# A change to a kernel

A Trainium2 kernel in raw Bass. Each change is traced through the code before it is run; then its result is given, and at the end why.

## The inputs

From the reference program:

~~~python
D_MODEL = 1024
BATCH = 1
SEQ = 1024
DEPTH = 2
GRID_W = 64
HEAD_DIM = 64
N_BRANCH = 4
BRANCH_W = 256
Q_BLOCK = 128
ROPE_THETA = 10000.0
EPS = 1e-6
NEG_INF = -1e30
MLA_HEADS = 4
MLA_Q_LORA = 256
MLA_KV_LORA = 128
MLA_NOPE = 64
MLA_ROPE = 32
MLA_V = 64
GQA_HEADS = 4
GQA_KV_HEADS = 2
DIL_PATTERNS = ((128, 1), (512, 4), (2048, 16))
DIL_GROUPS = 3
DIL_HEADS = 4
WIN_HEADS = 4
WIN_KV_HEADS = 2
WIN_HALF = 128
WIN_BLOCK = 128
T5_BUCKETS = 32
T5_MAX_DIST = 1024
T5_HEADS = DIL_GROUPS * DIL_HEADS + WIN_HEADS
IN_WIDTHS = (
    MLA_Q_LORA, MLA_KV_LORA, MLA_ROPE,
    GQA_HEADS * HEAD_DIM, GQA_KV_HEADS * HEAD_DIM, GQA_KV_HEADS * HEAD_DIM,
    DIL_GROUPS * DIL_HEADS * HEAD_DIM, DIL_GROUPS * DIL_HEADS * HEAD_DIM, DIL_GROUPS * DIL_HEADS * HEAD_DIM,
    WIN_HEADS * HEAD_DIM, WIN_KV_HEADS * HEAD_DIM, WIN_KV_HEADS * HEAD_DIM,
    N_BRANCH * BRANCH_W,
    N_BRANCH * D_MODEL,
)
IN_WIDTH = sum(IN_WIDTHS)
_drawn_inputs = setup_inputs
def setup_inputs(seed: int = 0) -> dict:
    key = jax.random.key(seed)
    ks = jax.random.split(key, 16)
    f32 = jnp.float32
    def nrm(k, shape, scale):
        return jax.random.normal(k, shape, f32) * scale
    def gain(k, shape):
        return 1.0 + 0.05 * jax.random.normal(k, shape, f32)
    return {
        "x": nrm(ks[0], (BATCH, SEQ, D_MODEL), 1.0),
        "norm_g": gain(ks[1], (DEPTH, D_MODEL)),
        "w_in": nrm(ks[2], (DEPTH, D_MODEL, IN_WIDTH), D_MODEL ** -0.5),
        "mla_q_norm_g": gain(ks[3], (DEPTH, MLA_Q_LORA)),
        "mla_kv_norm_g": gain(ks[4], (DEPTH, MLA_KV_LORA)),
        "w_mla_q_up": nrm(ks[5], (DEPTH, MLA_Q_LORA, MLA_HEADS * (MLA_NOPE + MLA_ROPE)), MLA_Q_LORA ** -0.5),
        "w_mla_kv_up": nrm(ks[6], (DEPTH, MLA_KV_LORA, MLA_HEADS * (MLA_NOPE + MLA_V)), MLA_KV_LORA ** -0.5),
        "gqa_q_norm_g": gain(ks[7], (DEPTH, HEAD_DIM)),
        "gqa_k_norm_g": gain(ks[8], (DEPTH, HEAD_DIM)),
        "win_sink": nrm(ks[9], (DEPTH, WIN_HEADS), 0.5),
        "t5_table": nrm(ks[10], (T5_BUCKETS, T5_HEADS), 0.2),
        "w_branch": nrm(ks[11], (DEPTH, N_BRANCH, BRANCH_W, D_MODEL), BRANCH_W ** -0.5),
        "w_out": nrm(ks[12], (DEPTH, D_MODEL, D_MODEL), D_MODEL ** -0.5),
        "final_norm_g": gain(ks[13], (D_MODEL,)),
    }
def setup_inputs(seed=0):
    import zlib
    import numpy as np
    out = dict(_drawn_inputs(seed))
    spreads = {}
    factors = {'norm_g': 6.371,
     'mla_q_norm_g': 8.0,
     'mla_kv_norm_g': 8.0,
     'gqa_q_norm_g': 8.0,
     'gqa_k_norm_g': 8.0,
     'win_sink': 8.0,
     't5_table': 4.069}
    for name, (base, spread) in spreads.items():
        noise = np.random.default_rng([zlib.crc32(name.encode()), seed]).standard_normal(out[name].shape)
        drawn = base * np.exp(spread * noise) if base else spread * noise
        out[name] = jnp.asarray(drawn.astype(out[name].dtype))
    for name, factor in factors.items():
        out[name] = (out[name] * factor).astype(out[name].dtype)
    return out
~~~

## The kernel

This version passes the check below. Parts that the changes do not touch are left out, as marked.

~~~python
from contextlib import ExitStack
import numpy as np
import concourse.bass as bass
from concourse import mybir
F32 = mybir.dt.float32
F32R = mybir.dt.float32r
ALU = mybir.AluOpType
ACT = mybir.ActivationFunctionType
AX = mybir.AxisListType
P = 128
S = 1024
D = 1024
DEPTH = 2
ST = S // P
KC = D // P
HALF = 512
NB = 4
BW = 256
BC = BW // P
HD = 64
HEADS = 4
EPS = 1e-6
# ... lines 23 to 25 left out
A_Q, A_KV, A_KR = 256, 128, 32
A_W = A_Q + A_KV + A_KR
# ... lines 28 to 58 left out
    for kind, ((half, dilation), stride) in enumerate(zip(PATTERNS + ((WIN, 1),), STRIDES + (1,))):
# ... lines 60 to 85 left out
    def settle(self):
        self.eng.wait_ge(self.sem, self.n)
def build(nc, x, norm_g, w_in, q_norm_g, kv_norm_g, w_q_up, w_kv_up, gqa_q_g, gqa_k_g, win_sink,
          t5_table, w_branch, w_out, final_g, c_onehot, c_mask, c_rope_a, c_rope_b, c_ident,
          out):
    with ExitStack() as ctx:
        def sb(name, shape, dt=F32):
            return ctx.enter_context(nc.sbuf_tensor(name, shape, dt))
# ... lines 94 to 103 left out
        xh = sb("xh", [P, KC, S], F32R)
        xl = sb("xl", [P, KC, S], F32R)
# ... lines 106 to 108 left out
        acc_m = acc[:, :].rearrange("p (k s) -> p k s", k=KC)
        ak_high, ak_rest = (acc_split[:, o:o + 4 * S].rearrange("p (h s) -> p h s", h=HEADS) for o in (0, 4 * S))
        rows_split = lent("rows_split", [P, 12 * P])
# ... lines 112 to 116 left out
        yh = sb("yh", [P, BC, S], F32R)
        toep_rows = lent("toep_rows", [HEADS, 4, TOEP], F32)
        yl = sb("yl", [P, BC, S], F32R)
# ... lines 120 to 126 left out
        gs_split = lent("gs_split", [P, BC, S])
        gs = sb("gs", [P, BC, S])
# ... lines 129 to 133 left out
        araw = att[:, 4096 - ST * A_W:].rearrange("p (t c) -> p t c", t=ST)
# ... lines 135 to 139 left out
        pt_split = lent("pt_split", [P, 2 * HALF])
# ... lines 141 to 146 left out
        bk_stack = sb("bk_stack", [P, 2, 2, S], F32R)
# ... lines 148 to 158 left out
        A_RING = 4
# ... lines 160 to 170 left out
        halfpow = sb("halfpow", [P, 64])
        stat = sb("stat", [P, 64])
        var = sb("var", [P, 64])
        rstd = sb("rstd", [P, 64])
        cst = sb("cst", [P, 4, 2, REC])
        U_MAX = 32
        mx = sb("mx", [P, U_MAX])
        nm = sb("nm", [P, U_MAX])
        ssum = sb("ssum", [P, U_MAX])
# ... lines 180 to 187 stand in the diff
        prob_flat = prob[:, :, :].rearrange("p b n -> p (b n)")
        pt_flat = ptsb[:, :, :].rearrange("p b n -> p (b n)")
        onehot = gs[0:T5_BUCKETS, :, :].rearrange("b c s -> b (c s)").rearrange("b (k o) -> b k o", k=4)
# ... lines 191 to 209 left out
        pair_out = pt_flat[:, 0:4 * P].rearrange("p (b n) -> p b n", b=2)
        xg = att[:, 0:2 * S].rearrange("p (b k t) -> p b k t", b=2, k=KC)
# ... lines 212 to 217 stand in the diff
        consts_in = sem("consts_in")
        ident_in = sem("ident_in")
# ... lines 220 to 238 left out
        var_set = each_layer("var_set")
        rstd_set = each_layer("rstd_set")
# ... lines 241 to 243 left out
        xh_set = each_layer("xh_set")
        xl_set = each_layer("xl_set")
# ... lines 246 to 251 left out
        silu_done = each_layer("silu_done")
        t_ready = each_layer("t_ready")
        t_freed_dve = each_layer("t_freed_dve")
# ... lines 255 to 257 left out
        cq_set = each_layer("cq_set")
# ... lines 259 to 265 left out
        lg_ready = each_layer("lg_ready")
# ... lines 267 to 275 left out
        yn_set = each_layer("yn_set")
# ... lines 277 to 280 left out
        yh_set = each_layer("yh_set")
        yl_set = each_layer("yl_set")
        mg_ready = each_layer("mg_ready")
        sig_set = each_layer("sig_set")
        mg_done = each_layer("mg_done")
        gates_done = each_layer("gates_done")
        gates_ahead = each_layer("gates_ahead")
# ... lines 288 to 290 left out
        dve_chain = sem("dve_chain")
# ... lines 292 to 299 left out
        tiles = []
# ... lines 301 to 303 left out
        tgroups = []
# ... lines 305 to 309 left out
        def wait_tbank(eng, g, l):
            if g >= 2:
                who, n = tgroups[g - 2]
                eng.wait_ge((t_freed_dve if who == "dve" else t_freed_act)[l], n)
        units = []
# ... lines 315 to 334 left out
        branches = []
        for n in range(NB):
# ... lines 337 to 365 left out
            elif n == 2:
                for g, r in enumerate(STRIDES):
                    L = S // r
# ... lines 369 to 446 left out
        def plan_units(u0, u1, y_by_tile, passes=()):
# ... lines 448 to 550 left out
        def freed(l, f):
            signal, count = fill_freed_at[f]
            return signal[l], count
# ... lines 554 to 558 left out
        def inc(ins, signal, n=1):
            ins.then_inc(signal, n)
# ... lines 561 to 680 left out
                    for t in p["tiles"]:
# ... lines 682 to 714 left out
        def _(pe):
# ... lines 716 to 721 left out
            for l in range(DEPTH):
# ... lines 723 to 730 left out
                def by_channel(dst, t, half, ks=range(KC), act=None):
                    toks = slice(half * HALF, (half + 1) * HALF)
                    ah, al = act or (xh, xl)
# ... lines 734 to 737 left out
                def window_tokens(w, r):
                    c, k0, m = w
                    lo = c + r * k0
                    return vT[:, lo:lo + r * (m - 1) + 1:r]
                def wait_fill(f):
                    if fill_bank[f] in fill_bank[:f]:
                        before = f - 1 - fill_bank[:f][::-1].index(fill_bank[f])
                        pe.wait_ge(*freed(l, before))
# ... lines 746 to 748 left out
                def one_product(dst, t, half, m, ks=range(KC), act=None):
                    i, form = divmod(m, 3)
                    k = ks[i]
                    toks = slice(half * HALF, (half + 1) * HALF)
                    w = (wh, wh, wl)[form][:, t % 2, k, :]
                    ah, al = act or (xh, xl)
# ... lines 755 to 766 left out
                def value_transposes(p, v):
                    g, idx, rows = p["v_groups"][v]
                    if v == 0:
                        pe.wait_ge(*freed(l, p["fill"] + (5 if "g" in p else 7)))
# ... lines 771 to 776 left out
                def wait_operands(p):
                    if "g" not in p:
                        pe.wait_ge(t_freed_act[l], tgroups[p["v_groups"][-1][0]][1])
                    pe.wait_ge(*freed(l, p["fill"] + (3 if "g" in p else 5)))
                    pe.wait_ge(stack_twice[l], 4 * fill_copy[p["fill"] + 1][2])
                    if p is branches[2]["passes"][0]:
                        pe.wait_ge(*freed(l, p["fill"] + 5))
                def merge_part(m0, m1):
                    mms = 3 * WSLOT
                    for m in range(m0, m1):
                        h, i = divmod(m, mms)
                        t = branches[2]["merge_tiles"][h // 2]
                        count = 4 * KC + h
                        if i == 0:
                            pe.wait_ge(w_split[l], t + 1)
                            if h:
                                pe.wait_ge(sig_set[l], count)
                        if i == FILL_MMS and h:
                            pe.wait_ge(mg_done[l], count)
                        if i < FILL_MMS:
                            one_product(ps[:, 2, :], t, h % 2, i)
                        else:
                            ins = one_product(ps[:, 3, :], t, h % 2, i - FILL_MMS, range(KC, WSLOT), (yh, yl))
                            if i == mms - 1:
                                inc(ins, mg_ready[l])
                def tok_step(t, kk, st, bank, w):
# ... lines 803 to 809 stand in the diff
                        pe.matmul(dst, ah, bl, start=False, stop=False, skip_group_check=True)
                        ins = pe.matmul(dst, al, bh, start=False, stop=last, skip_group_check=True)
                    return ins
                def tok_product(tt, w, enter, ready, banks=range(ST), ahead=0, kks_ahead=2):
# ... lines 814 to 831 left out
                def tok_ahead(st):
                    if l:
                        pe.wait_ge(out_added[l - 1], ST + 4 + st + 1)
                    pe.wait_ge(xl_set[l], st + 1)
                    for kk in range(2):
                        pe.wait_ge(w_split[l], tok_a[kk] + 1)
# ... lines 838 to 871 left out
                def values(s, u0):
# ... lines 873 to 878 left out
                    for g, chunks in u["groups"]:
                        who, count = tgroups[g]
                        pe.wait_ge(t_freed_dve[l] if who == "dve" else t_freed_act[l], count)
# ... lines 882 to 899 left out
                def dense_attention(b):
                    u0, u1 = b["span"]
                    y = iter(b["y"])
                    for s, begun, paired, tiles_of in dense_steps(b):
                        for st in tiles_of(s - 6):
# ... lines 905 to 910 stand in the diff
                        if paired(s - 4):
                            pair = (s - 4) // 2
                            pe.wait_ge(pair_emptied[l], pair + 1)
                            for e, v in enumerate(pair_units(pair)):
# ... lines 915 to 918 left out
                        if paired(s - 3):
# ... lines 920 to 922 left out
                            pe.wait_ge(t_freed_dve[l], tgroups[u["groups"][-1][0]][1])
# ... lines 924 to 946 left out
                def enter_a(kk, st):
                    if kk == 0:
                        pe.wait_ge(xl_set[l], st + 1)
                tok_product(tok_a, A_W, enter_a, tok_ready[l], A_BANKS, AHEAD)
                merged = 0
                for b in branches:
# ... lines 953 to 958 left out
                    for i, t in enumerate(b["gate_tiles"] if n == 1 else []):
                        pe.wait_ge(w_split[l], t + 1)
                        for half in range(2):
                            pe.wait_ge(mg_done[l], merged - 3 + 2 * i + half)
                            fill(f + 2 * i + half, t, half)
                    if n == 3:
                        def dilated_y(half):
                            pe.wait_ge(yn_set[l], half + 1)
                            for st in range(half * 4, half * 4 + 4):
                                y_transposes(branches[2]["y"][st], yc[:, half, st % 4, :])
                        for j, t in enumerate(p["tiles"]):
# ... lines 970 to 978 left out
                    for j, t in enumerate(p["tiles"]):
# ... lines 980 to 982 left out
                        for half in range(2):
                            if n == 2 and j < 2:
                                pe.wait_ge(mg_done[l], merged - 3 + 2 * j + half)
                            fill(f + 2 * j + half, t, half)
                    if n == 3:
                        for i, t in enumerate(b["gate_tiles"]):
                            pe.wait_ge(w_split[l], t + 1)
                            for half in range(2):
                                fill(b["gate_fill"] + 2 * i + half, t, half)
# ... lines 992 to 998 stand in the diff
                            fills_part(b["gate_fill"], b["gate_tiles"], PREP_PART * s, PREP_PART * (s + 1))
                            if s < ST:
                                g = b["prep"]["cq", s]
                                pe.wait_ge(cq_set[l], s + 1)
# ... lines 1003 to 1007 left out
                            if 0 <= s - 1 < ST:
                                i = s - 1
                                pe.wait_ge(t_freed_dve[l], tgroups[b["prep"]["cq", i]][1])
# ... lines 1011 to 1030 left out
                    if n < 2:
                        if n == 0:
# ... lines 1033 to 1039 stand in the diff
                            pe.wait_ge(yl_set[l], 2 * 3)
                    if n < 2:
                        dense_attention(b)
                    y = iter(b["y"])
                    ring = units[u0]["ring"]
                    lt, lv, ly = lags(u0)
                    keys_tile = branches[3]["passes"][0]["tiles"][:1]
                    if n >= 2:
                        for s in range(u0, u1 + ly):
                            k, i = divmod(s - u0, 16)
                            if s < u1:
                                if n == 2 and k and i == 0:
                                    wait_operands(b["passes"][k])
# ... lines 1053 to 1058 stand in the diff
                                values(s - lv, u0)
                            if u0 <= s - lt < u1:
# ... lines 1061 to 1068 left out
                                    fills_part(b["gate_fill"], b["gate_tiles"] + keys_tile, GATE_PART * i, GATE_PART * (i + 1))
                            if n == 2 and s >= u1:
                                m = GATE_PART * 16 + TAIL_PART * (s - u1)
                                fills_part(b["gate_fill"], b["gate_tiles"] + keys_tile, m, m + TAIL_PART)
# ... lines 1073 to 1087 left out
                    if n == 3:
                        pe.wait_ge(mg_done[l], merged)
                    pe.wait_ge(exp_done[l], b["passes"][-1]["units"][1])
                    last_y = b["y"][-1]
                    pe.wait_ge(t_freed_dve[l], tgroups[last_y][1])
# ... lines 1093 to 1097 left out
                    for i, t in enumerate(b["merge_tiles"]):
                        pe.wait_ge(w_split[l], t + 1)
                        for half in range(2):
                            if merged % 16 >= 4:
                                pe.wait_ge(mg_done[l], merged - 3)
# ... lines 1103 to 1106 left out
                            if i == 0:
                                pe.wait_ge(yl_set[l], 2 * n + half + 1)
                            if merged % 16 >= 2:
                                pe.wait_ge(mg_done[l], merged - 1)
# ... lines 1111 to 1121 left out
                def enter_out(kk, st):
                    if kk == 0 and st not in (4, 5):
                        pe.wait_ge(mg_done[l], merged + (st - 3 if st < 4 else st - 7))
                    if st == 0:
                        pe.wait_ge(xl_set[l], ST + 2 * kk + 2)
                tok_product(out_tiles[:4], HALF, enter_out, out_ready[l])
                for st in range(ST):
                    bank = 4 + st % 4
                    pe.wait_ge(out_added[l], bank + 1 if st < 4 else ST + st - 3)
                    toks = slice(st * P, (st + 1) * P)
                    for kk in range(4):
# ... lines 1133 to 1139 stand in the diff
                            ins = pe.matmul(ps[:, bank, :], al, bh, start=False, stop=kk == 3 and k == 1)
                    inc(ins, out_ready[l])
# ... lines 1142 to 1144 left out
        def _(act):
# ... lines 1146 to 1162 left out
            chain = Chain(act, act_chain)
            rows_normed(0)
            for l in range(DEPTH):
# ... lines 1166 to 1208 left out
                def empty_fill(p, j, n):
# ... lines 1210 to 1213 left out
                    bank = ps[:, fill_bank[f], :]
# ... lines 1215 to 1218 left out
                    for e in range(2):
                        own = slice(e * HD, (e + 1) * HD)
                        high = stack_at(p, kind, j, e)[0]
                        inc(act.activation(place(high[own, :]), seen(bank[own, :]), ACT.Copy,
                                           scale=-SCALE if kind == "q" else 1.0), stack_high[l])
                def empty_values(p, v, n):
                    g, idx, rows = p["v_groups"][v]
# ... lines 1226 to 1233 stand in the diff
                def silu_sigmoid(b, j):
                    f = b["gate_fill"] + j
                    c, half = divmod(j, 2)
                    if b["n"] == 3:
                        act.wait_ge(yl_set[l], 2 * 2 + half + 1)
                    act.wait_ge(fill_ready[l], f + 1)
                    inc(act.activation(gs[:, c, half * HALF:(half + 1) * HALF], ps[:, fill_bank[f], :],
# ... lines 1241 to 1250 stand in the diff
                for b in branches:
                    n = b["n"]
                    if n in (1, 2):
                        act.wait_ge(mg_done[l], merged)
                    if n == 1:
                        for j in range(2 * BC):
                            silu_sigmoid(b, j)
                    p = b["passes"][0]
                    if n == 2:
# ... lines 1260 to 1265 stand in the diff
                        for j in range(2):
# ... lines 1267 to 1271 left out
                    if n == 0:
                        for s in range(1, ST + 4):
# ... lines 1274 to 1289 left out
                            if 0 <= s - 3 < ST:
# ... lines 1291 to 1294 left out
                                toks = slice(i * P, (i + 1) * P)
# ... lines 1296 to 1303 left out
                    lt, lv, ly = lags(u0)
                    if n < 2:
# ... lines 1306 to 1310 left out
                        for s, begun, paired, _ in dense_steps(b):
# ... lines 1312 to 1315 left out
                            if paired(s - 3):
                                pair = (s - 3) // 2
                                act.wait_ge(pair_ready[l], pair + 1)
                                if pair >= 2:
                                    act.wait_ge(pv_done[l], 2 * pair - 2)
# ... lines 1321 to 1349 left out
                                for j in range(2 * len(after["tiles"])):
                                    if i == emptied_in(j):
                                        empty_fill(after, j, n)
                    if n == 2:
                        act.wait_ge(lg_ready[l], u1)
                        for j in range(2):
                            empty_fill(branches[3]["passes"][0], j, 3)
                        for half in range(2):
                            act.wait_ge(dil_diff[l], half + 1)
                            inc(act.activation(d_exp, d_arg, ACT.Exp), dil_exp[l])
                            act.wait_ge(yn_set[l], 1)
                            for j in range(2 + 2 * half, 4 + 2 * half):
                                empty_fill(branches[3]["passes"][0], j, 3)
# ... lines 1363 to 1381 stand in the diff
                            for g, high in zip(branches[1]["prep"][st], (bq_stack, bk_stack[:, :, 0, :])):
                                act.wait_ge(t_ready[l], g + 1)
                                c = high.shape[1]
# ... lines 1385 to 1391 stand in the diff
        def _(dve):
            dve.memset(halfpow[:, :], -0.5).then_inc(halfpow_set, 1)
            dve.wait_ge(consts_in, 16 * 3)
            dve.tensor_scalar(table, table, -1.0, None, ALU.mult).then_inc(table_negated, 1)
            dve.wait_ge(toep_made, 4)
            dve.tensor_tensor(toep_rows[:, :, :], ps[0:HEADS, 0:4, :], maskrow[:, :, :], ALU.add).then_inc(toep_masked, 1)
            dve.wait_ge(ident_in, 16)
            dve.tensor_tensor(fold[:, :], ident[:, 0:HD], ident[:, HD:2 * HD], ALU.add).then_inc(fold_set, 1)
            def row_gains(m, st):
# ... lines 1401 to 1403 left out
                if st >= 2:
                    dve.wait_ge(xh_set[m], st - 1)
                    dve.wait_ge(xl_set[m], st - 1)
# ... lines 1407 to 1413 left out
            def row_rests(m, st):
                toks = slice(st * P, (st + 1) * P)
                dve.wait_ge(xh_set[m], st + 1)
# ... lines 1417 to 1426 left out
            chain = Chain(dve, dve_chain)
# ... lines 1428 to 1434 left out
            for l in range(DEPTH):
                def step(ins):
                    chain.add(ins)
                    chain.settle()
# ... lines 1439 to 1450 stand in the diff
                    if u["who"] == "act":
# ... lines 1452 to 1460 left out
                    if s - u["ring"] >= u0:
                        dve.wait_ge(t_ready[l], units[s - u["ring"]]["groups"][-1][0] + 1)
# ... lines 1463 to 1493 left out
                    inc(dve.tensor_scalar(yn[:, u["st"] % 2, h * HD:(h + 1) * HD], u["o"],
                                          rs[:, s % U_MAX:s % U_MAX + 1], None, ALU.mult), o_freed_dve[l])
                def gated(g, st):
                    toks = slice(st * P, (st + 1) * P)
# ... lines 1498 to 1501 left out
                for st in range(ST):
# ... lines 1503 to 1505 left out
                    chain.add(dve.tensor_tensor_reduce(
                        prob_flat[:, 0:A_Q], araw[:, st, 0:A_Q], araw[:, st, 0:A_Q], 1.0 / A_Q, 0.0, ALU.mult, ALU.add,
                        stat[:, 2 * st:2 * st + 1]))
# ... lines 1509 to 1516 stand in the diff
                    dve.wait_ge(silu_set[l], b["n"] * 2 * BC + j + 1)
                    inc(dve.tensor_tensor(gs[:, c, toks], ps[:, fill_bank[b["gate_fill"] + j], :], gs[:, c, toks],
                                          ALU.mult), silu_done[l])
                def stack_rests(p, f):
# ... lines 1521 to 1524 left out
                    _, count, _ = fill_copy[f]
                    place, seen = fill_tokens(p, half)
                    bank = ps[:, fill_bank[f], :]
                    base = STACKS_B + 2 * (count - 1)
                    for e in range(2):
                        own, other = slice(e * HD, (e + 1) * HD), slice((1 - e) * HD, (2 - e) * HD)
                        high, rest = stack_at(p, kind, j, e)
                        dve.wait_ge(stack_high[l], base + e + 1)
                        if kind == "q":
                            ins = dve.scalar_tensor_tensor(place(rest[other, :]), seen(bank[own, :]), -SCALE,
                                                           place(high[own, :].bitcast(F32)), ALU.mult, ALU.subtract)
                            continue
                        ins = dve.tensor_tensor(place(rest[own, :]), seen(bank[own, :]),
                                                place(high[own, :].bitcast(F32)), ALU.subtract)
# ... lines 1539 to 1549 stand in the diff
                        step(dve.tensor_tensor(sg, ps[:, bank, :], sg, ALU.mult))
                        inc(dve.tensor_tensor(dst, dst, sg, ALU.add), mg_done[l])
                merged = 0
                for b in branches:
                    n = b["n"]
                    if n in (1, 3):
# ... lines 1556 to 1567 stand in the diff
                            if s < ST:
                                g = b["prep"]["cq", s]
# ... lines 1570 to 1607 left out
                            if 0 <= s - 3 < ST:
                                i = s - 3
                                g = b["prep"]["k", i]
                                toks = slice(i * P, (i + 1) * P)
                                dve.wait_ge(ak_set[l], i + 1)
# ... lines 1613 to 1618 stand in the diff
                    y = iter(b["y"])
                    lt, lv, ly = lags(u0)
                    def rest_part(x, part):
                        g = units[x]["groups"][part][0]
                        dve.wait_ge(pt_high[l], 2 * x + part + 1)
                        slot, some = x % SLOTS, slice(4 * part, 4 * part + 4)
                        inc(dve.tensor_tensor(pt_slots[:, slot, 1, some, :],
# ... lines 1626 to 1631 stand in the diff
                            maxima(s, u0)
                        if paired(s - 5):
# ... lines 1634 to 1641 left out
                    if n >= 2:
                        for s in range(u0, u1 + ly):
# ... lines 1644 to 1649 left out
                            if u0 <= s - lt < u1:
                                for g, chunks in units[s - lt]["groups"]:
                                    if tgroups[g][0] == "dve":
# ... lines 1653 to 1656 left out
                                        while i < len(chunks):
# ... lines 1658 to 1660 left out
                                            ins = dve.tensor_copy(ptsb[0:m, pg % 2, i * P:k * P],
                                                                  ps[0:m, 4 + g % 2, i * P:k * P])
# ... lines 1663 to 1668 stand in the diff
                                h = (s - u0) // 2 - 1
                                merge_product(4 * KC + h, h, 3, sig_mid[:, h % 2, :])
# ... lines 1671 to 1673 left out
                                for j in range(2 * len(after["tiles"])):
# ... lines 1675 to 1680 left out
                    if n == 2:
# ... lines 1682 to 1684 left out
                        for half in range(2):
# ... lines 1686 to 1692 left out
                            for g in range(GROUPS):
                                ins = dve.tensor_tensor(d_arg4[:, g], d_min, field(g, HD), ALU.subtract)
# ... lines 1695 to 1715 left out
                                    stack_rests(windowed, f)
                            for st in range(half * 4, half * 4 + 4):
# ... lines 1718 to 1728 stand in the diff
                    if n == 0:
                        for st in range(ST):
# ... lines 1731 to 1733 left out
                    for i in range(2 * KC):
                        c, half = divmod(i, 2)
                        if n == 0 and half == 0 and c < 4:
# ... lines 1737 to 1740 left out
                            for st in (2 * c, 2 * c + 1):
                                step(dve.tensor_tensor(b_cos, b_rows[st], b_rows[st], ALU.mult))
                                step(dve.tensor_reduce(stat[:, 6 * st:6 * st + 6],
# ... lines 1744 to 1750 stand in the diff
                                    return a.rearrange("p (h c) -> p h c", h=6)
                                def part(a, x1):
# ... lines 1753 to 1772 left out
                                    dve.wait_ge(t_ready[l], branches[1]["prep"][st - 1][1] + 1)
                                over = [P, 6, 2, HD]
# ... lines 1775 to 1782 stand in the diff
                            st = i - KC
                            gq, gk = branches[1]["prep"][st]
                            toks = slice(st * P, (st + 1) * P)
                            dve.wait_ge(stack_high[l], 2 * st + 1)
                            rest = bq_stack[HD:, :, toks]
                            inc(dve.tensor_tensor(rest, ps[HD:, 4 + gq % 2, :].rearrange("p (c t) -> p c t", c=HEADS),
                                                  rest.bitcast(F32), ALU.subtract), t_freed_dve[l])
                            dve.wait_ge(stack_high[l], 2 * st + 2)
# ... lines 1791 to 1797 stand in the diff
                    dve.wait_ge(x_in[st], 16 * (l + 2))
                    dve.wait_ge(out_ready[l], st + 1)
                    inc(dve.tensor_tensor(dst, ps[:, st, :], dst, ALU.add), out_added[l])
# ... lines 1801 to 1814 left out
        def _(pool):
# ... lines 1816 to 1819 left out
            for l in range(DEPTH):
                highs = 2 if l else 0
                ahead_tiles = branches[1]["merge_tiles"][:2] + branches[3]["merge_tiles"][:1]
                def split_ahead(t):
# ... lines 1824 to 1826 left out
                    raw, high, rest = (a[:, t % 2, :, 0:w] for a in (wraw2, wh2, wl2))
# ... lines 1828 to 1830 left out
                def split(t):
                    nonlocal highs
                    source, parts, branch, kk = tiles[t]
                    w = sum(p[1] for p in parts)
                    pool.wait_ge(raw_in[t % 2], 16 * loads_by(t, l))
                    late = t in out_tiles[4:]
# ... lines 1837 to 1841 left out
                    elif t - 2 in ahead_tiles:
                        pool.wait_ge(gates_ahead[l], 2 * ahead_tiles.index(t - 2) + 2)
                        parts = [tuple(a[:, t % 2, k, 0:w] for a in (wraw, wh, wl))
                                 for k in (slice(0, KC), slice(KC, WSLOT))]
# ... lines 1846 to 1853 stand in the diff
                            pool.wait_ge(gates_done[l], 1)
# ... lines 1855 to 1859 left out
                        ins = pool.tensor_tensor(rest, raw, high.bitcast(F32), ALU.subtract)
                    inc(ins, w_split[l])
                def power(i, lo, hi):
                    pool.wait_ge(var_set[l], i + 1)
                    inc(pool.tensor_tensor(rstd[:, lo:hi], var[:, lo:hi], halfpow[:, lo:hi], ALU.pow), rstd_set[l])
                twices = 0
                def keys_twice(p):
                    nonlocal twices
                    pool.wait_ge(w_split[l], splits)
                    for f in range(p["fill"], p["fill"] + 2):
                        pool.wait_ge(*freed(l, f))
# ... lines 1871 to 1877 left out
                twice_after = {p["tiles"][0] + (2 if "g" in p else 3): p for b in branches[2:] for p in b["passes"]}
                def queries(pair):
                    st, h = pair // HEADS * 2, pair % HEADS
                    ring = aq_ring[pair % A_RING]
                    src = aqT[0:QA, h, st * P:(st + 2) * P]
                    pool.wait_ge(t_freed_act[l], tgroups[branches[0]["prep"]["q", st + 1]][1])
                    if pair == A_RING // 2:
                        pool.wait_ge(up_ready[l], ST)
                    if pair >= A_RING:
                        pool.wait_ge(lg_ready[l], 2 * (pair - A_RING) + 2)
                    inc(pool.tensor_copy(ring[0:QA, 0, :], src), aq_high[l])
                    pool.wait_ge(aq_high[l], pair + 1)
                    inc(pool.tensor_tensor(ring[0:QA, 1, :], src, ring[0:QA, 0, :].bitcast(F32), ALU.subtract), aq_set[l])
                tok_b = branches[1]["tok_tiles"]
                for t in range(len(tiles)):
# ... lines 1893 to 1904 left out
                    if t == tok_b[1]:
                        for pair in range(A_RING, 2 * ST):
                            queries(pair)
                    splits = t + 1
# ... lines 1909 to 1917 stand in the diff
                for st in range(ST):
# ... lines 1919 to 1934 left out
~~~

## The check

Each version is built for the chip and then run in the instruction-level simulator with its race detector on. The run must end, and the outputs must be finite and agree with the reference within bounds. A version can fail by a data race, a semaphore race, a deadlock, NaN or inf, wrong values, a read of memory that it has not written, or a refusal by the build. The simulator fills memory that was never written with NaN and refuses most reads of bytes that still belong to an earlier tile.

## Change 1, to the kernel above

~~~diff
--- before.py
+++ after.py
@@ -180,8 +180,11 @@
         rs = sb("rs", [P, U_MAX])
         vT = prob[:, 1, :]
         late_w = [[a.rearrange("p (k c) -> p k c", k=2) for a in pair]
-                  for pair in [(bk_stack[:, i, 0, :], bk_stack[:, i, 1, :]) for i in range(2)] +
+                  for pair in [(gs_split[:, 0, :], gs_split[:, 1, :]), (pt_split[:, :], rows_split[:, 0:S])] +
                   [(y[:, 0, :], y[:, 1, :]) for y in (yh, yl)]]
+        merged_parts = [(bk_stack[:, k, 0, :], bk_stack[:, k, 1, :]) if k < 2 else (xh[:, k, :], xl[:, k, :])
+                        for k in range(KC)]
+        x_parts = [(xh[:, k, :], xl[:, k, :]) for k in range(KC)]
         wraw2 = wraw[:, :, 0:KC, :].rearrange("p b (k x) c -> p b k (x c)", k=2)
         wh2 = wh[:, :, 0:KC, :].rearrange("p b (k x) c -> p b k (x c)", k=2)
         wl2 = wl[:, :, 0:KC, :].rearrange("p b (k x) c -> p b k (x c)", k=2)
@@ -212,6 +215,7 @@
         sig = gs[:, :, :].rearrange("p c s -> p (c s)").rearrange("p (b n) -> p b n", b=4)
         fin_g = att[:, 0:D]
         squares = att[:, 2 * S:4 * S].rearrange("p (b n) -> p b n", b=2)
+        warm = sb("warm", [P, 1])
         ps = ctx.enter_context(nc.psum_tensor("ps", [P, 8, HALF], F32))
         def each_layer(name, n=DEPTH):
             return [sem(f"{name}_{i}") for i in range(n)]
@@ -803,7 +807,7 @@
                     toks = slice(st * P, (st + 1) * P)
                     dst = ps[:, bank, 0:w]
                     for k in range(2):
-                        ah, al = xh[:, 2 * kk + k, toks], xl[:, 2 * kk + k, toks]
+                        ah, al = (a[:, toks] for a in (merged_parts if tiles[t][0] == "out" else x_parts)[2 * kk + k])
                         bh, bl = wh2[:, t % 2, k, 0:w], wl2[:, t % 2, k, 0:w]
                         first, last = kk == 0 and k == 0, kk == 3 and k == 1
                         pe.matmul(dst, ah, bh, start=first, stop=False, skip_group_check=True)
@@ -905,6 +909,8 @@
                             pe.wait_ge(o_freed_dve[l], units[s - 6]["o_count"])
                             y_transposes(next(y), yn[:, st % 2, :])
                         if begun(s):
+                            if s == u0 + 1:
+                                pe.wait_ge(*freed(l, b["gate_fill"] + 3))
                             if s - 2 >= u0:
                                 pe.wait_ge(exp_done[l], s - 1)
                             logits(s)
@@ -992,7 +998,7 @@
                             if i == 0:
                                 for v in range(len(p["v_groups"])):
                                     value_transposes(p, v)
-                        pe.wait_ge(silu_done[l], 4 * 2 * BC)
+                        pe.wait_ge(*freed(l, b["gate_fill"] + 1))
                     if n == 0:
                         pe.wait_ge(upw_in, 32 * (l + 1))
                         for s in range(ST + 3):
@@ -1033,7 +1039,7 @@
                             pe.wait_ge(t_freed_dve[l], tgroups[b["prep"]["k", ST - 1]][1])
                         else:
                             pe.wait_ge(t_freed_dve[l], tgroups[b["prep"][ST - 1][1]][1])
-                        pe.wait_ge(*freed(l, p["fill_end"] - 1))
+                        pe.wait_ge(*freed(l, b["gate_fill"] + 1))
                     else:
                         wait_operands(p)
                         if n == 3:
@@ -1053,6 +1059,8 @@
                                 if s - 2 >= u0:
                                     pe.wait_ge(nm_set[l], s - 1)
                                 logits(s)
+                            if n == 3 and s - lv == u0:
+                                pe.wait_ge(*freed(l, b["gate_fill"] + 3))
                             if u0 <= s - lv < u1:
                                 if n == 2 and (s - lv - u0) % 16 == 0:
                                     pe.wait_ge(t_freed_act[l], tgroups[b["passes"][(s - lv - u0) // 16]["v_groups"][-1][0]][1])
@@ -1133,7 +1141,7 @@
                         if st == 0:
                             pe.wait_ge(w_split[l], out_tiles[4 + kk] + 1)
                         for k in range(2):
-                            ah, al = xh[:, 2 * kk + k, toks], xl[:, 2 * kk + k, toks]
+                            ah, al = (a[:, toks] for a in merged_parts[2 * kk + k])
                             bh, bl = late_w[kk][0][:, k, :], late_w[kk][1][:, k, :]
                             pe.matmul(ps[:, bank, :], ah, bh, start=kk == 0 and k == 0, stop=False)
                             pe.matmul(ps[:, bank, :], ah, bl, start=False, stop=False)
@@ -1226,8 +1234,11 @@
                     dst = cv[p["hp"]] if n == 2 else bv
                     empty_group(g, dst[0:rows, idx[0]:idx[0] + len(idx), :],
                                 ps[0:rows, 4 + g % 2, 0:len(idx) * P].rearrange("p (t c) -> p t c", c=P))
-                def merge_gate(count, bank, dst, ring):
-                    act.wait_ge(mg_ready[l], count + 1)
+                def merge_gate(count, bank, dst, ring, ahead=0):
+                    if ahead:
+                        act.wait_ge(gates_ahead[l], ahead)
+                    else:
+                        act.wait_ge(mg_ready[l], count + 1)
                     if count % 16 >= ring:
                         act.wait_ge(mg_done[l], count + 1 - ring)
                     inc(act.activation(dst, ps[:, bank, :], ACT.Sigmoid), sig_set[l])
@@ -1241,10 +1252,10 @@
                                        ACT.Sigmoid), silu_set[l])
                 def merged_high(k):
                     act.wait_ge(mg_done[l], 6 * KC + 2 * k + 2)
-                    inc(act.activation(xh[:, k, :], acc_m[:, k, :], ACT.Copy), xh_set[l])
-                def split_high(n):
-                    act.wait_ge(t_freed_dve[l], tgroups[branches[n]["y"][-1]][1])
-                    for half in range(2):
+                    inc(act.activation(merged_parts[k][0], acc_m[:, k, :], ACT.Copy), xh_set[l])
+                def split_high(n, halves=range(2)):
+                    for half in halves:
+                        act.wait_ge(t_freed_dve[l], tgroups[branches[n]["y"][4 * half + 3]][1])
                         toks = slice(half * HALF, (half + 1) * HALF)
                         inc(act.activation(yh[:, :, toks], gs[:, :, toks], ACT.Copy), yh_set[l])
                 merged = 0
@@ -1260,6 +1271,7 @@
                         for j in range(2 * len(p["tiles"])):
                             empty_fill(p, j, n)
                     if n == 3:
+                        act.wait_ge(yn_set[l], 2)
                         split_high(2)
                         for j in (6, 7):
                             empty_fill(p, j, n)
@@ -1363,19 +1375,22 @@
                     if n == 2:
                         merged += 2 * KC
                         continue
-                    split_high(n)
+                    split_high(n, (0,))
+                    if n:
+                        act.activation(warm[:, :], halfpow[:, 0:1], ACT.Sigmoid)
+                    split_high(n, (1,))
                     if n == 0:
                         for st in range(ST):
                             act.wait_ge(tok_ready[l], ST + st + 1)
                             act.activation(b_rows[st], ps[:, st, 0:BW + P], ACT.Copy)
                             inc(act.activation(vb[st][:, :, 0:HD], ps[:, st, BW + P:].rearrange("p (h c) -> p h c", h=2),
                                                ACT.Copy), tok_freed[l])
-                    act.wait_ge(yl_set[l], 2 * (n + 1))
                     for i in range(2 * KC):
-                        if merged == 8 * KC - 1:
-                            act.wait_ge(gates_done[l], 1)
-                            merged_high(0)
-                        merge_gate(merged, merged % 4, sig[:, merged % 4, :], 4)
+                        if i < 2:
+                            act.wait_ge(yl_set[l], 2 * n + i + 1)
+                        if n == 3 and i in (4, 6):
+                            merged_high(i // 2 - 2)
+                        merge_gate(merged, merged % 4, sig[:, merged % 4, :], 4, (0, i + 1, 0, i + 5)[n] if i < (0, 4, 0, 2)[n] else 0)
                         merged += 1
                         if n == 0 and i >= KC:
                             st = i - KC
@@ -1385,7 +1400,8 @@
                                 inc(act.activation(high[:, :, st * P:(st + 1) * P],
                                                    ps[:, 4 + g % 2, 0:c * P].rearrange("p (c t) -> p c t", c=c),
                                                    ACT.Copy), stack_high[l])
-                for k in range(1, KC):
+                act.wait_ge(gates_done[l], 1)
+                for k in range(2, KC):
                     merged_high(k)
                 rows_normed(l + 1)
         @block.vector
@@ -1439,12 +1455,15 @@
                 chain.add(dve.tensor_scalar(gqg[:, 0, :], gqg[:, 0, :], -SCALE, None, ALU.mult))
                 chain.add(dve.tensor_scalar(nsink[:, :], sink[:, :], -1.0, None, ALU.mult))
                 pg = 0
-                powers = 0
-                def rsqrt_mean(n):
-                    nonlocal powers
-                    inc(dve.tensor_scalar(var[:, 0:n], stat[:, 0:n], 1.0, EPS, ALU.mult, ALU.add), var_set[l])
-                    powers += 1
-                    dve.wait_ge(rstd_set[l], powers)
+                def mean_set(lo, hi):
+                    inc(dve.tensor_scalar(var[:, lo:hi], stat[:, lo:hi], 1.0, EPS, ALU.mult, ALU.add), var_set[l])
+                def scale_latents(s):
+                    if s % 4 == 0:
+                        dve.wait_ge(rstd_set[l], s // 4 + 1)
+                    dve.tensor_scalar(araw[:, s, 0:A_Q], araw[:, s, 0:A_Q], rstd[:, 2 * s:2 * s + 1],
+                                      None, ALU.mult)
+                    inc(dve.tensor_scalar(araw[:, s, A_Q:A_Q + A_KV], araw[:, s, A_Q:A_Q + A_KV],
+                                          rstd[:, 2 * s + 1:2 * s + 2], None, ALU.mult), cq_set[l])
                 def maxima(s, u0):
                     u = units[s]
                     dve.wait_ge(lg_ready[l], s + 1)
@@ -1509,8 +1528,11 @@
                     chain.add(dve.tensor_tensor_reduce(
                         prob_flat[:, A_Q:A_Q + A_KV], araw[:, st, A_Q:A_Q + A_KV], araw[:, st, A_Q:A_Q + A_KV], 1.0 / A_KV, 0.0,
                         ALU.mult, ALU.add, stat[:, 2 * st + 1:2 * st + 2]))
-                chain.settle()
-                rsqrt_mean(2 * ST)
+                    if st % 4 == 3:
+                        chain.settle()
+                        mean_set(2 * st - 6, 2 * st + 2)
+                    if st == 5:
+                        scale_latents(0)
                 def silu(b, j):
                     c, half = divmod(j, 2)
                     toks = slice(half * HALF, (half + 1) * HALF)
@@ -1539,11 +1561,13 @@
                     inc(ins, stack_rest[l])
                 def merged_rest(k):
                     dve.wait_ge(xh_set[l], ST + k + 1)
-                    inc(dve.tensor_tensor(xl[:, k, :], acc_m[:, k, :], xh[:, k, :].bitcast(F32), ALU.subtract), xl_set[l])
+                    high, rest = merged_parts[k]
+                    inc(dve.tensor_tensor(rest, acc_m[:, k, :], high.bitcast(F32), ALU.subtract), xl_set[l])
                 def merge_product(count, i, bank, sg):
                     c, half = divmod(i, 2)
                     dst = acc_m[:, c, half * HALF:(half + 1) * HALF]
                     dve.wait_ge(sig_set[l], count + 1)
+                    dve.wait_ge(mg_ready[l], count + 1)
                     if count < 2 * KC:
                         inc(dve.tensor_tensor(dst, ps[:, bank, :], sg, ALU.mult), mg_done[l])
                     else:
@@ -1556,12 +1580,6 @@
                         for j in range(2 * BC):
                             silu(b, j)
                     if n == 0:
-                        def scale_latents(s):
-                            dve.tensor_scalar(araw[:, s, 0:A_Q], araw[:, s, 0:A_Q], rstd[:, 2 * s:2 * s + 1],
-                                              None, ALU.mult)
-                            inc(dve.tensor_scalar(araw[:, s, A_Q:A_Q + A_KV], araw[:, s, A_Q:A_Q + A_KV],
-                                                  rstd[:, 2 * s + 1:2 * s + 2], None, ALU.mult), cq_set[l])
-                        scale_latents(0)
                         for s in range(ST + 4):
                             if s + 1 < ST:
                                 scale_latents(s + 1)
@@ -1613,6 +1631,11 @@
                                 inc(dve.tensor_tensor(ak_rest[0:QA, :, toks],
                                                       ps[0:QA, 4 + g % 2, :].rearrange("p (h t) -> p h t", h=HEADS),
                                                       ak_high[0:QA, :, toks].bitcast(F32), ALU.subtract), t_freed_dve[l])
+                    def y_rests(n, half):
+                        toks = slice(half * HALF, (half + 1) * HALF)
+                        dve.wait_ge(yh_set[l], 2 * n + half + 1)
+                        inc(dve.tensor_tensor(yl[:, :, toks], gs[:, :, toks], yh[:, :, toks].bitcast(F32),
+                                              ALU.subtract), yl_set[l])
                     u0, u1 = b["span"]
                     if n == 3:
                         dve.wait_ge(bias_in[3], 16 * HEADS * (l + 1))
@@ -1626,6 +1649,8 @@
                                               ps[:, 4 + g % 2, :].rearrange("p (j t) -> p j t", t=P),
                                               pt_slots[:, slot, 0, some, :].bitcast(F32), ALU.subtract), t_freed_dve[l])
                     for s, begun, paired, tiles_of in dense_steps(b) if n < 2 else []:
+                        if s == u1 + 5:
+                            y_rests(n, 0)
                         for st in tiles_of(s - 6):
                             gated(next(y), st)
                         if begun(s):
@@ -1663,6 +1688,8 @@
                                             i = k
                                         inc(ins, t_freed_dve[l])
                                     pg += 1
+                            if n == 3 and s == u1 + ly - 1:
+                                y_rests(n, 0)
                             if n != 2 and u0 <= s - ly < u1 and units[s - ly]["head"] == HEADS - 1:
                                 gated(next(y), units[s - ly]["st"])
                             if n == 3 and s > u0 and (s - u0) % 2 == 0 and s - u0 <= 4 * KC:
@@ -1718,11 +1745,9 @@
                                 gated(b["y"][st], st)
                         for f in range(windowed["fill"] + 4, windowed["fill"] + 6):
                             stack_rests(windowed, f)
-                    for half in range(2):
-                        toks = slice(half * HALF, (half + 1) * HALF)
-                        dve.wait_ge(yh_set[l], 2 * n + half + 1)
-                        inc(dve.tensor_tensor(yl[:, :, toks], gs[:, :, toks], yh[:, :, toks].bitcast(F32),
-                                              ALU.subtract), yl_set[l])
+                    if n == 2:
+                        y_rests(n, 0)
+                    y_rests(n, 1)
                     if n == 2:
                         merged += 2 * KC
                         continue
@@ -1744,7 +1769,8 @@
                                                        b_cos.rearrange("p (h c) -> p h c", h=6), AX.X, ALU.add))
                         if n == 0 and half == 0 and c == 3:
                             step(dve.tensor_scalar(stat[:, 0:6 * ST], stat[:, 0:6 * ST], 1.0 / HD, None, ALU.mult))
-                            rsqrt_mean(6 * ST)
+                            mean_set(0, 6 * ST)
+                            dve.wait_ge(rstd_set[l], 3)
                         if n == 0 and c >= 4:
                             for st in (2 * (c - 4) + half,):
                                 def heads(a):
@@ -1775,8 +1801,8 @@
                                 inc(dve.tensor_tensor(b_out, heads(b_cos).unsqueeze(2).to_broadcast(over),
                                                       heads(b_sin).unsqueeze(2).to_broadcast(over), ALU.add), rope_set[l])
                                 dve.wait_ge(rope_set[l], ST + st + 1)
-                        if merged == 8 * KC - 1:
-                            merged_rest(0)
+                        if n == 3 and i in (5, 7):
+                            merged_rest(i // 2 - 2)
                         merge_product(merged, i, 6 + merged % 2, sig[:, merged % 4, :])
                         merged += 1
                         if n == 0 and c >= 4:
@@ -1791,7 +1817,7 @@
                             inc(dve.tensor_tensor(bk_stack[:, :, 1, toks],
                                                   ps[:, 4 + gk % 2, 0:2 * P].rearrange("p (c t) -> p c t", c=2),
                                                   bk_stack[:, :, 0, toks].bitcast(F32), ALU.subtract), t_freed_dve[l])
-                for k in range(1, KC):
+                for k in range(2, KC):
                     merged_rest(k)
                 for st in range(ST):
                     dst = acc_x[:, st, 0:HALF]
@@ -1846,8 +1872,8 @@
                     else:
                         parts = [tuple(a[:, t % 2, 0:WSLOT if branch is not None else KC, 0:w] for a in (wraw, wh, wl))]
                     for part, (raw, high, rest) in enumerate(parts):
-                        if late and i < 2:
-                            pool.wait_ge(lg_ready[l], len(units))
+                        if late and i == 0:
+                            pool.wait_ge(mg_done[l], 8 * KC)
                         elif late:
                             pool.wait_ge(mg_ready[l], 8 * KC)
                         elif t == out_tiles[1]:
@@ -1909,9 +1935,10 @@
                     if t in twice_after:
                         keys_twice(twice_after[t])
                     if t == branches[0]["gate_tiles"][0]:
-                        power(0, 0, 2 * ST)
+                        power(0, 0, ST)
+                        power(1, ST, 2 * ST)
                     if t == branches[0]["merge_tiles"][4]:
-                        power(1, 0, 6 * ST)
+                        power(2, 0, 6 * ST)
                 if l + 1 < DEPTH:
                     for t in range(2):
                         split_ahead(t)
~~~

### Trace

1. The hunks, in order.
- `late_w[0]` moves to `gs_split`, and `late_w[1]` to `pt_split` and `rows_split`. `merged_parts` puts chunks 0 and 1 in `bk_stack`; `x_parts` is new.
- `warm`, [P, 1], is added.
- `tok_step` and the late out product read `merged_parts`.
- PE waits for gate fills are split: `gate_fill + 1` early, `gate_fill + 3` later (dense at `u0 + 1`, n=3 at the first `values`).
- `merge_gate` gains `ahead` on `gates_ahead`. `merged_high` gets new targets. `split_high` waits per half, with a `yn_set` 2 wait before `split_high(2)`.
- ACT merge: the `warm` activation, per-half `yl_set` waits, chunks 0 and 1 at i=4 and 6, and `gates_done` before k=2.
- DVE: `mean_set` in two parts, `scale_latents(0)` at st=5, `merge_product` also waits `mg_ready`, `y_rests(n, 0)` moves into the loops, `merged_rest` at i=5 and 7.
- Pool: late tile 0 waits `mg_done` 64, and there are three `power` calls.

2. `late_w` in `gs_split`. `sig` is a view of `gs`, so could Pool overwrite a live sigmoid? The wait for the first late tile is `pool.wait_ge(mg_done[l], 8 * KC)`, 64, raised by the last product that reads `sig`. DVE products run in order and each waits for its sigmoid. Closed. The other late tiles come later in Pool's stream, so 64 covers them too. The shape is 1024 values as 2 x 512; `rows_split` has 1536 columns and lends 1024. The lines that say what else lies over `rows_split` are left out. In the next layer `gs` is first written by `silu_sigmoid`, after a `fill_ready` that PE raises behind its out products.

3. Can Pool's wait for 64 close a cycle? Products up to 63 need the merge tiles of branch 3, `w_split` before any out tile, and PE's first out phase needs only `out_tiles[:4]`. PE needs `out_tiles[4 + kk]` only in the second phase. No cycle.

4. `bk_stack` for merged chunks 0 and 1. `merged_high(0)` runs at n=3, i=4, when PE may still be reading `xh` for gates, hence the other buffer. Who still reads `bk_stack`? The logits are the last to read it. ACT has passed `split_high(3, (1,))`, which waits for `y[7]`, downstream of every logit. Old late weights are no longer stored there. Closed.
Completeness of the data: k=0 waits mg_done 50, products 48 and 49; k=1 waits 52. DVE has done i=0..3 by itself before its i=5 and i=7 rests, and ACT at i=4 has already issued sigmoids 48..51. DVE at i=5 waits `xh_set` ST+1, given after mg_done 50. DVE at i=7 waits ST+2, given after mg_done 52. No cycle.
k=2..7 write `xh[:, k]` and `xl[:, k]`; ACT waits `gates_done` first, and DVE waits ACT's `xh_set`. PE waits `xl_set` ST+2kk+2, which still counts in order of k.

5. `tok_step` picks by `tiles[t][0] == "out"`. The lines that fill `tiles` are left out, so the tag itself cannot be confirmed. Other tok tiles take `x_parts`, the former operands.

6. Sigmoid destination against `y_rests`. Formerly both halves of `yl` were waited for. Now i=0 waits 2n+1 and writes `sig[:, 0]`, which is `gs[:, 0, 0:512]`, half 0 only: that read by `y_rests(n, 0)` is finished. i=1 waits 2n+2 and writes `gs[:, 0, 512:1024]`. i=2 and 3 follow both. `merged % 4` is 0 at each branch start (0, 16, 48). Closed.

7. `ahead`. Pool's wait `2 * ahead_tiles.index(t - 2) + 2` shows the counts: branch 1 tiles give 1..4, the branch 3 tile 5 and 6. The tuple gives i+1 for i<4 at n=1 and i+5 for i<2 at n=3. These agree. Pool overwrites weights on those counts, so they mark finished gates. ACT then reads banks 0..3 while PE writes products in 6 and 7, different banks. DVE used to get the product's completion through `sig_set`; `dve.wait_ge(mg_ready[l], count + 1)` now supplies it. PE reuses gate bank count%4 after mg_done, which follows both.

8. `split_high` at half 0. For n<2, tiles 0..3 are gated long before `y[3]` is awaited. DVE at s=u1+5 waits `yh_set` 2n+1 before gating the last tiles. Does ACT need that DVE step to leave its loop? DVE's last `paired(s - 5)` is at s=u1+4, so all units are served by then; the printed ACT waits are on `pair_ready` and `pv_done`, PE signals. PE's wait before the last transposes is `o_freed_dve`, already given. No cycle in the printed lines.
For n=3, could half 0 of `yh` be overwritten while `merge_part` of branch 2 still reads it? `mg_ready` rises only at `i == mms - 1`, after the product that reads `(yh, yl)`. DVE's products 32..47 fall at s-u0=2..32, in its loop, and need sigmoids that ACT issues in its own loop, ahead of `split_high(3)`. Those sigmoids use the default `ahead=0` unless a left-out line says otherwise. DVE's `y_rests(3, 0)` at u1+ly-1 is after product 47 at s=u1 when ly exceeds 1, and needs ACT's half-0 copy, which needs only `y[3]`. Closed.
For n=2, waiting for `yn_set` 2 is weaker than the old wait for the last y, since DVE raises it before gating half 1; no new cycle.

9. Norm split. st=3: `mean_set(0, 8)`. st=7: `mean_set(8, 16)`. Pool `power(0, 0, 8)`, `power(1, 8, 16)`, `power(2, 0, 48)` wait `var_set` 1, 2, 3. DVE waits `rstd_set` 1 at `scale_latents(0)`, 2 at `scale_latents(4)`, 3 before rope. Each settle precedes its `mean_set`.
Deadlock at st=5? `power(0)` needs only var_set 1, from st=3, once Pool reaches the gate tile. That needs slot t-2, freed by PE's token products, which do not wait for DVE's st=6 or 7 in the printed lines. Then `power(1)` blocks Pool until st=7, while DVE already has `rstd_set` 1. Closed. `var[0:48]` is rewritten only after DVE has seen `rstd_set` 2 at `scale_latents(4)`.

10. `warm`. It reads `halfpow[:, 0:1]`, written by DVE's memset. Is ACT ordered after it? Pool's `power` reads `halfpow`; DVE waits `rstd_set`, then raises signals ACT awaits before n=1. DVE is strict FIFO by the Trainium skill's PSUM page, and `t_freed_dve` comes far later than the memset. Nobody reads `warm`; the writer is ACT alone. Four bytes of growth per partition.

11. Relaxed PE waits. At n=1 the fills wait mg_done 13, 14, 15, 16, which release banks 0, 1, 2, 3 in that order, so the fills sit in banks 0..3. Dense logits use a ring of two units with two banks each: the first needs fills +0 and +1, the second +2 and +3. The new wait at `s == u0 + 1` stands before `logits(s)`. Closed for n=1, and n=0 has the same form.
For n=3, `gate_fill + 1` comes before the loop and +3 before the first `values`. Fills +2 and +3 must then not be in banks 2 and 3, which `merge_part` may enter earlier. `fill_bank` is left out, so this stays open; the wait's place fits value banks.

12. Weighing. The riskiest new access is the sigmoid written into `gs` while branch data is being split, closed by `act.wait_ge(yl_set[l], 2 * n + i + 1)`; the second is late weights in `gs`, closed by mg_done 64. The open points, among them the tile tag, the n=3 gate banks and the overlay of `rows_split`, rest on unprinted lines, and no printed line contradicts them. The forecast is a pass, with a PSUM or SBUF race as the main alternative.

Verdict before the run: it passes the check (chance of passing: 74 in 100).

### Result

The version passed the check. It also gave the right result on a Trainium2 chip.

## Why change 1 passed

A near version failed with a data race:

~~~text
PsumBankConflict: PSUM bank conflict (core 0): DVE READ(ps) and the earlier PE WRITE(ps) both use PSUM bank 6, partitions 0-31, and nothing orders them: the earlier instruction is PE instruction #2826 and engine DVE is only synchronized with PE instructions through #2820.
Prior Instruction I-4121 :  PE Matmult out=[dt.float32@ps_set+3072:[[4096, 128], [1, 512]]] in=[dt.float32r@yh_set+1024:[[2048, 128], [1, 512]], dt.float32r@wl_set+1152:[[2560, 128], [1, 128]]] start_tensor_calc=False stop_tensor_calc=True tile_size=(128, 128) tile_position=(0, 0)  update:S[mg_ready_0]++1
[cut]
~~~

From that version to this one:

~~~diff
--- before.py
+++ after.py
@@ -1272,4 +1272,5 @@
                             empty_fill(p, j, n)
                     if n == 3:
+                        act.wait_ge(yn_set[l], 2)
                         split_high(2)
                         for j in (6, 7):
@@ -1567,4 +1568,5 @@
                     dst = acc_m[:, c, half * HALF:(half + 1) * HALF]
                     dve.wait_ge(sig_set[l], count + 1)
+                    dve.wait_ge(mg_ready[l], count + 1)
                     if count < 2 * KC:
                         inc(dve.tensor_tensor(dst, ps[:, bank, :], sg, ALU.mult), mg_done[l])
~~~

The easiest place to break is the product that multiplies a sigmoid by PE's result. In the kernel before the change, `act.wait_ge(mg_ready[l], count + 1)` stood before every sigmoid of `merge_gate`, so DVE's wait on `sig_set` also carried PE's completion of the product in bank 6 or 7. `merge_gate` may now wait on `gates_ahead` instead. That covers only the gate in banks 0 to 3, so `sig_set` can rise while the product is still being accumulated.

`dve.wait_ge(mg_ready[l], count + 1)` in `merge_product` restores the missing edge before DVE reads `ps[:, bank, :]`.

The near version lacks that line. It also lacks `act.wait_ge(yn_set[l], 2)`, but that wait stands in ACT's stream before `split_high(2)` and does not make DVE wait for the product. The message names PE writing `ps_set+3072`, which is 6 * 512, bank 6, from `yh`, with `update:S[mg_ready_0]++1`. This is the closing matmul of a product. DVE reads bank 6 while synchronized with PE only through #2820, and the writer is #2826. The message does not give the count. It is likely one of the early sigmoids at n=1 or n=3.

The deciding rule, from the message and the PSUM page: a TensorE write and a VectorE read of one bank and quadrant must be ordered. `mg_ready` on the matmul itself is a completion signal.

The trace in hindsight. Step 7 decided it: `sig_set` formerly carried the product's completion, and the added `mg_ready` wait now supplies it. Its counts recompute: 1 to 4 at n=1, 5 and 6 at n=3.

Step 1 says "`y_rests(n, 0)` moves into the loops"; for n=2 it stays after the loop, under `if n == 2:`.

Step 5 (the tile tag), step 2 (the overlay of `rows_split`) and step 11 rested on left-out lines. In step 11, "a ring of two units with two banks each" and the placing of the fills in banks 0 to 3 are inferences, since `fill_bank` and the ring are not printed. The pass, in the simulator and on the chip, shows no fault from these doubts.

To carry over. When a producer's wait is swapped for an earlier signal, as `mg_ready` for `gates_ahead` here, list every consumer that relied on the old wait through the producer's semaphore, and check that each is now ordered after its other operand, by a wait of its own or through another signal that carries its completion.
